# A change to a kernel

A Trainium2 kernel in Tile for eight cores. Each change is traced through the code before it is run; then its result is given, and at the end why.

## The inputs

From the reference program:

~~~python
D_MODEL = 1024
BATCH = 1
SEQ = 256
DEPTH = 2
HEAD_DIM = 64
MOBA_HEADS = 4
MOBA_BLOCK = 256
MOBA_TOPK = 3
SWA_Q_HEADS = 4
SWA_KV_HEADS = 2
SWA_WINDOW = 128
DIFF_HEADS = 4
DIFF_V_DIM = 2 * HEAD_DIM
A_Q = MOBA_HEADS * HEAD_DIM
B_Q = SWA_Q_HEADS * HEAD_DIM
B_KV = SWA_KV_HEADS * HEAD_DIM
C_QK = DIFF_HEADS * 2 * HEAD_DIM
C_V = DIFF_HEADS * DIFF_V_DIM
N_BRANCH = 3
SPLIT_SIZES = (A_Q, A_Q, A_Q, B_Q, B_KV, B_KV, C_QK, C_QK, C_V, N_BRANCH * D_MODEL)
IN_COLS = A_Q * 3 + B_Q + 2 * B_KV + 2 * C_QK + C_V + N_BRANCH * D_MODEL
D_FF = 2816
FFN_HALF = 0.5
ROPE_THETA = 10000.0
Q_BLOCK = 128
EPS = 1e-6
NEG = -1e30
kernel_name = "hybrid_moba_swa_diff_macaron"
_drawn_inputs = setup_float32
def setup_float32(seed: int = 0) -> dict:
    key = jax.random.key(0)
    ks = jax.random.split(key, 32)
    L, D, F, dh = DEPTH, D_MODEL, D_FF, HEAD_DIM
    def w(k, shape, fan_in):
        return jax.random.normal(k, shape, jnp.float32) * fan_in ** -0.5
    def gain(k, shape):
        return 1.0 + 0.02 * jax.random.normal(k, shape, jnp.float32)
    def small(k, shape, sc):
        return sc * jax.random.normal(k, shape, jnp.float32)
    return {
        "x": jax.random.normal(ks[0], (BATCH, SEQ, D), jnp.float32),
        "ffn1_norm": gain(ks[1], (L, D)),
        "ffn1_w_gate": w(ks[2], (L, D, F), D),
        "ffn1_w_up": w(ks[3], (L, D, F), D),
        "ffn1_w_down": w(ks[4], (L, F, D), F),
        "mix_norm": gain(ks[5], (L, D)),
        "w_in": w(ks[6], (L, D, IN_COLS), D),
        "moba_q_norm": gain(ks[7], (L, dh)),
        "moba_k_norm": gain(ks[8], (L, dh)),
        "swa_q_norm": gain(ks[9], (L, dh)),
        "swa_k_norm": gain(ks[10], (L, dh)),
        "swa_sinks": small(ks[11], (L, SWA_Q_HEADS), 0.5),
        "diff_q_norm": gain(ks[12], (L, dh)),
        "diff_k_norm": gain(ks[13], (L, dh)),
        "diff_lambda_q1": small(ks[14], (L, dh), 0.1),
        "diff_lambda_k1": small(ks[15], (L, dh), 0.1),
        "diff_lambda_q2": small(ks[16], (L, dh), 0.1),
        "diff_lambda_k2": small(ks[17], (L, dh), 0.1),
        "diff_subln": gain(ks[18], (L, DIFF_V_DIM)),
        "w_branch_a": w(ks[19], (L, A_Q, D), A_Q),
        "w_branch_b": w(ks[20], (L, B_Q, D), B_Q),
        "w_branch_c": w(ks[21], (L, C_V, D), C_V),
        "w_out": w(ks[22], (L, D, D), D),
        "ffn2_norm": gain(ks[23], (L, D)),
        "ffn2_w_gate": w(ks[24], (L, D, F), D),
        "ffn2_w_up": w(ks[25], (L, D, F), D),
        "ffn2_w_down": w(ks[26], (L, F, D), F),
    }
def setup_float32(seed=0):
    import zlib
    import numpy as np
    out = dict(_drawn_inputs(seed))
    spreads = {}
    factors = {'ffn1_norm': 3.959,
     'moba_q_norm': 8.0,
     'moba_k_norm': 8.0,
     'swa_q_norm': 8.0,
     'swa_k_norm': 8.0,
     'swa_sinks': 200.0,
     'diff_q_norm': 5.961,
     'diff_k_norm': 5.378,
     'diff_subln': 14.348,
     'ffn2_norm': 5.393}
    for name, (base, spread) in spreads.items():
        noise = np.random.default_rng([zlib.crc32(name.encode()), seed]).standard_normal(out[name].shape)
        drawn = base * np.exp(spread * noise) if base else spread * noise
        out[name] = __import__('jax').numpy.asarray(drawn.astype(out[name].dtype))
    for name, factor in factors.items():
        out[name] = (out[name] * factor).astype(out[name].dtype)
    return out
def setup_inputs():
    return {k: jnp.asarray(v).astype(jnp.bfloat16) for k, v in setup_float32(0).items()}
~~~

## The kernel

This version passes the check below.

~~~python
import math
import numpy as np
from concourse import mybir
import concourse.bass as bass
A = mybir.ActivationFunctionType
OP = mybir.AluOpType
AX = mybir.AxisListType
F32, F16, BF, I32 = mybir.dt.float32, mybir.dt.float16, mybir.dt.bfloat16, mybir.dt.int32
G = [list(range(8))]
CORES = ("core_a", "core_b", "hbm")
MAGIC = 1597463007.0
def input_shard_spec():
    s = {}
    for f in ("ffn1", "ffn2"):
        s[f + "_w_gate"] = (None, None, CORES)
        s[f + "_w_up"] = (None, None, CORES)
        s[f + "_w_down"] = (None, CORES, None)
    for b in "abc":
        s["w_branch_" + b] = (None, None, CORES)
    s["w_out"] = (None, CORES, None)
    return s
def _constants():
    pos = np.arange(256, dtype=np.float32)
    inv = (10000.0 ** (-np.arange(0, 64, 2, dtype=np.float32) / 64)).astype(np.float32)
    ang = pos[:, None] * inv[None]
    cs = np.stack([np.cos(ang), np.sin(ang)], 1).reshape(2, 128, 2, 32)
    cs = cs.transpose(1, 0, 2, 3).reshape(128, 128)
    uni = np.zeros((128, 128 + 128 + 64), np.float32)
    uni[:, 0:128] = np.eye(128)
    uni[:, 128:256] = cs
    uni[:, 256:320] = np.concatenate([np.eye(64), np.eye(64)], 0)
    per = np.zeros((8, 128, 64 + 16), np.float32)
    mask = np.zeros((8, 128, 2, 2, 256), np.float32)
    q = np.arange(128)[:, None]
    k = np.arange(256)[None]
    for c in range(8):
        swa, par = c >= 4, c % 2
        per[c, par * 64 + np.arange(64), np.arange(64)] = 1.0
        per[c, :, 64] = float(swa)
        per[c, :, 65] = float(not swa)
        per[c, 0:64, 66] = 1.0
        per[c, 64:, 67] = -1.0
        if swa:
            per[c, :, 68 + c - 4] = 1.0
        per[c, :, 72] = 0.0 if swa else -1e30
        for h in range(2):
            qa = h * 128 + q
            ok = (k <= qa) & ((qa - k < 128) if swa else True)
            mask[c, :, h, 0] = np.where(ok, 0.0, -1e30)
            qc = h * 128 + par * 64 + (q % 64)
            mask[c, :, h, 1] = np.where(k <= qc, 0.0, -1e30)
    return uni, per, mask.reshape(8, 128, 1024)
def kernel(tc, ins, outs):
    nc = tc.nc
    out = outs[0]
    V, S, GP, PE, SY = nc.vector, nc.scalar, nc.gpsimd, nc.tensor, nc.sync
    uni_np, per_np, mask_np = _constants()
    uni_d = nc.inline_tensor(uni_np, name="c_uni")
    per_d = nc.inline_tensor(per_np, name="c_per")
    mask_d = nc.inline_tensor(mask_np.astype(mybir.dt.np(BF)), name="c_mask")
    pid = SY.partition_id()
    x = ins["x"]
    pool = tc.sbuf_pool(name="w", bufs=1)
    wk = tc.sbuf_pool(name="wk", bufs=2)
    w1 = tc.sbuf_pool(name="w1", bufs=1)
    ps_a = tc.psum_pool(name="psa", bufs=3)
    ps_b = tc.psum_pool(name="psb", bufs=2)
    ps_c = tc.psum_pool(name="psc", bufs=3)
    with pool as pool, wk as wk, w1 as w1, ps_a as ps_a, ps_b as ps_b, ps_c as ps_c:
        def st(shape, dt, name):
            return pool.tile(shape, dt, name=name)
        uni = st([128, 320], F32, "uni")
        per = st([128, 80], F32, "per")
        xo = st([32, 1024], BF, "xo")
        grow = st([50, 128], BF, "grow")
        for h in range(2):
            SY.dma_start(out=xo[h * 16:(h + 1) * 16, :], in_=x[0, bass.ds(pid * 16 + h * 128, 16), :])
        SY.dma_start(out=uni[:], in_=uni_d[:, :])
        norms = ["ffn1_norm", "mix_norm", "ffn2_norm"]
        for i, n in enumerate(norms):
            S.dma_start(out=grow[i * 16:(i + 1) * 16, :], in_=ins[n][:, :].rearrange("l (c p) -> (l c) p", p=128))
        S.dma_start(out=grow[48:50, :], in_=ins["diff_subln"][:, :])
        SY.dma_start(out=per[:], in_=per_d[bass.ds(pid, 1), :, :].rearrange("o p f -> (o p) f"))
        W = [dict(), dict()]
        def load_ffn(l, f, split):
            w = W[l][f] = dict(
                g=st([128, 8, 384], BF, f"wg{l}{f}"),
                u=st([128, 8, 384], BF, f"wu{l}{f}"),
                d=st([128, 3, 1024], BF, f"wd{l}{f}"),
            )
            gd = ins[f + "_w_gate"][l].rearrange("(c p) n -> p c n", p=128)
            ud = ins[f + "_w_up"][l].rearrange("(c p) n -> p c n", p=128)
            dd = ins[f + "_w_down"][l]
            GP.memset(w["g"][:, :, 352:384], 0.0)
            GP.memset(w["u"][:, :, 352:384], 0.0)
            cuts = [(0, 128), (128, 256), (256, 352)] if split else [(0, 352)]
            for a, b in cuts:
                SY.dma_start(out=w["g"][:, :, a:b], in_=gd[:, :, a:b])
                SY.dma_start(out=w["u"][:, :, a:b], in_=ud[:, :, a:b])
            SY.dma_start(out=w["d"][:, 0:2, :], in_=dd[0:256, :].rearrange("(j p) n -> p j n", p=128))
            SY.dma_start(out=w["d"][0:96, 2, :], in_=dd[256:352, :])
        def load_mix(l):
            w = W[l]
            w["qkv"] = st([128, 8, 576], BF, f"wqkv{l}")
            w["gate"] = st([128, 8, 3, 128], BF, f"wgate{l}")
            w["bab"] = st([64, 8, 128], BF, f"wbab{l}")
            w["bc"] = st([128, 4, 128], BF, f"wbc{l}")
            w["out"] = st([128, 1024], BF, f"wo{l}")
            wi = ins["w_in"][l].rearrange("(c p) n -> p c n", p=128)
            hd = pid // 2
            swa = pid // 4
            srcs = [
                (0, 128, hd * 128 + 1280), (128, 128, hd * 128 + 1792),
                (256, 64, pid * 64 + swa * 512),
                (320, 64, pid * 64 * (1 - swa) + 256 + swa * (768 + (hd - 2) * 64)),
                (384, 64, pid * 64 * (1 - swa) + 512 + swa * (640 + (hd - 2) * 64)),
                (448, 128, hd * 128 + 2304),
            ]
            for o, n, s in srcs:
                SY.dma_start(out=w["qkv"][:, :, o:o + n], in_=wi[:, :, bass.ds(s, n)])
            for i in range(3):
                SY.dma_start(out=w["gate"][:, :, i, :], in_=wi[:, :, bass.ds(pid * 128 + 2816 + i * 1024, 128)])
            SY.dma_start(out=w["bab"][:, 0:4, :], in_=ins["w_branch_a"][l].rearrange("(r p) n -> p r n", p=64))
            SY.dma_start(out=w["bab"][:, 4:8, :], in_=ins["w_branch_b"][l].rearrange("(r p) n -> p r n", p=64))
            SY.dma_start(out=w["bc"][:], in_=ins["w_branch_c"][l].rearrange("(r p) n -> p r n", p=128))
            SY.dma_start(out=w["out"][:], in_=ins["w_out"][l])
        load_ffn(0, "ffn1", True)
        gb = st([128, 6, 2, 64], BF, "gb")
        for i, n in enumerate(["moba_q_norm", "moba_k_norm", "swa_q_norm", "swa_k_norm", "diff_q_norm", "diff_k_norm"]):
            S.dma_start(out=gb[:, i], in_=ins[n][:, :].partition_broadcast(128))
        lb = st([128, 4, 2, 64], BF, "lb")
        for i, n in enumerate(["q1", "k1", "q2", "k2"]):
            S.dma_start(out=lb[:, i], in_=ins["diff_lambda_" + n][:, :].partition_broadcast(128))
        sk = st([128, 2, 4], BF, "sk")
        S.dma_start(out=sk[:], in_=ins["swa_sinks"][:, :].partition_broadcast(128))
        maskb = st([128, 2, 2, 256], BF, "maskb")
        SY.dma_start(out=maskb[:].rearrange("p h m k -> p (h m k)"), in_=mask_d[bass.ds(pid, 1), :, :].rearrange("o p f -> (o p) f"))
        load_mix(0)
        load_ffn(0, "ffn2", False)
        load_ffn(1, "ffn1", False)
        load_mix(1)
        load_ffn(1, "ffn2", False)
        ident = {F32: uni[:, 0:128]}
        idt = st([128, 128], F16, "id16")
        V.tensor_copy(out=idt[:], in_=uni[:, 0:128])
        ident[F16] = idt[:]
        idb = st([128, 128], BF, "idb")
        V.tensor_copy(out=idb[:], in_=uni[:, 0:128])
        ones = st([128, 128], BF, "ones")
        V.memset(ones[:], 1.0)
        sel2 = st([128, 64], F32, "sel2")
        sel = {F32: per[:, 0:64]}
        gps = ps_c.tile([128, 512], F32, name="psc")
        PE.matmul(gps[:, 0:50], lhsT=grow[:], rhs=idb[0:50, 0:50], start=True, stop=True)
        gT = st([128, 50], F32, "gT")
        V.tensor_copy(out=gT[:], in_=gps[:, 0:50])
        xT = [st([128, 8, 16], F32, f"xT{h}") for h in range(2)]
        xps = ps_c.tile([128, 512], F32, name="psc")
        for c in range(8):
            PE.matmul(xps[:, c * 32:(c + 1) * 32], lhsT=xo[:, c * 128:(c + 1) * 128], rhs=idb[0:32, 0:32], start=True, stop=True)
        xv = xps[:, 0:256].rearrange("p (c h t) -> p c h t", c=8, h=2)
        for h in range(2):
            V.tensor_copy(out=xT[h][:], in_=xv[:, :, h, :])
        def rsqrt(ss, shape, scale, tag):
            v = wk.tile(shape, F32, name="rv_" + tag)
            y = wk.tile(shape, F32, name="ry_" + tag)
            t = wk.tile(shape, F32, name="rt_" + tag)
            V.tensor_scalar(out=v[:], in0=ss, scalar1=scale, scalar2=1e-6, op0=OP.mult, op1=OP.add)
            V.tensor_scalar(out=y[:].bitcast(I32), in0=v[:].bitcast(I32), scalar1=-0.5, scalar2=MAGIC, op0=OP.mult, op1=OP.add)
            for _ in range(2):
                V.scalar_tensor_tensor(out=t[:], in0=y[:], scalar=-0.5, in1=y[:], op0=OP.mult, op1=OP.mult)
                V.tensor_tensor(out=t[:], in0=t[:], in1=v[:], op=OP.mult)
                V.scalar_tensor_tensor(out=y[:], in0=t[:], scalar=1.5, in1=y[:], op0=OP.add, op1=OP.mult)
            return y
        cnt = [0]
        def uid():
            cnt[0] += 1
            return str(cnt[0])
        def gather(h, sends, dst_shapes, dts):
            dsts = [w1.tile([s[0], 8, s[1]], dt, name=f"ag{i}_{h}", tag=f"ag{i}_{h}") for i, (s, dt) in enumerate(zip(dst_shapes, dts))]
            with tc.collective(replica_groups=G, shared_outs=[d[:] for d in dsts], sems=1, stream=f"s{h}") as cc:
                (recv,) = cc.sems
                inc = 0
                for d, s in zip(dsts, sends):
                    inc += cc.remote_dma_broadcast_einops(d[:], s, remote_sem=recv, repeat="R p f -> S p R f")
                cc.wait_inc(recv, inc, acquire=[d[:] for d in dsts])
            return dsts
        def alltoall(h, send, F, dt):
            dst = w1.tile([128, 8, F], dt, name=f"aa{h}", tag=f"aa{h}")
            with tc.collective(replica_groups=G, shared_outs=[dst[:]], sems=1, stream=f"s{h}") as cc:
                (recv,) = cc.sems
                inc = cc.remote_dma_broadcast_einops(dst[:], send, remote_sem=recv, rearrange="R p S f -> S p R f")
                cc.wait_inc(recv, inc, acquire=[dst[:]])
            return dst
        def norm_gather(h, l, ni, hl, tmaj=False):
            sq = w1.tile([128, 8, 16], BF, name=f"sq{h}")
            V.tensor_tensor(out=sq[:], in0=xT[h][:], in1=xT[h][:], op=OP.mult)
            sp = ps_c.tile([128, 512], F32, name="psc")
            for c in range(8):
                PE.matmul(sp[:, 0:16], lhsT=ones[:], rhs=sq[:, c, :], start=(c == 0), stop=(c == 7))
            xg = w1.tile([128, 8, 16], F32, name=f"xg{h}")
            gcol = gT[:, ni * 16 + l * 8: ni * 16 + l * 8 + 8]
            V.tensor_tensor(out=xg[:], in0=xT[h][:], in1=gcol.unsqueeze(2).to_broadcast([128, 8, 16]), op=OP.mult)
            r = rsqrt(sp[:, 0:16], [128, 16], 1.0 / 1024, f"n{h}")
            rb = r[:].unsqueeze(1).to_broadcast([128, 8, 16])
            shp = [128, 16, 8] if tmaj else [128, 8, 16]
            hi = w1.tile(shp, F16, name=f"xhi{h}")
            ct = (lambda a: a[:].rearrange("p t c -> p c t")) if tmaj else (lambda a: a[:])
            if not hl:
                V.tensor_tensor(out=ct(hi), in0=xg[:], in1=rb, op=OP.mult)
                sends = [hi]
            else:
                xn = w1.tile([128, 8, 16], F32, name=f"xn{h}")
                lo = w1.tile(shp, F16, name=f"xlo{h}")
                V.tensor_tensor(out=xn[:], in0=xg[:], in1=rb, op=OP.mult)
                V.tensor_copy(out=ct(hi), in_=xn[:])
                V.tensor_tensor(out=ct(lo), in0=xn[:], in1=ct(hi), op=OP.subtract)
                sends = [hi, lo]
            d = gather(h, [s[:].rearrange("p a b -> p (a b)") for s in sends], [(128, 128)] * len(sends), [F16] * len(sends))
            if tmaj:
                return [t[:].rearrange("p r (t c) -> p (r t) c", c=8) for t in d]
            return [t[:].rearrange("p r (c t) -> p r c t", c=8) for t in d]
        def residual(h, lhs, rhs, KT, coef, hp):
            send = w1.tile([128, 8, 8, 16], F32 if hp else F16, name=f"send{h}", tag=f"send{h}")
            sv = send[:].rearrange("p r c t -> p c r t")
            for half in range(2):
                ps = ps_b.tile([128, 512], F32, name="psb")
                for cc_ in range(4):
                    c = half * 4 + cc_
                    for k in range(KT):
                        PE.matmul(ps[:, cc_ * 128:(cc_ + 1) * 128], lhsT=lhs(k, c), rhs=rhs(k), start=(k == 0), stop=(k == KT - 1))
                pv = ps[:].rearrange("p (c r t) -> p c r t", c=4, r=8)
                if half == 0:
                    S.activation(out=sv[:, 0:4], in_=pv, func=A.Copy)
                else:
                    V.tensor_copy(out=sv[:, 4:8], in_=pv)
            dst = alltoall(h, send[:].rearrange("p r c t -> p r (c t)"), 128, F32 if hp else F16)
            if hp:
                red = w1.tile([128, 128], F32, name=f"red{h}")
                V.tensor_reduce(out=red[:], in_=dst[:].rearrange("p s f -> p f s"), axis=AX.X, op=OP.add)
                rr = red[:]
            else:
                rp = ps_c.tile([128, 512], F32, name="psc")
                for s in range(8):
                    PE.matmul(rp[:, 0:128], lhsT=idt[:], rhs=dst[:, s, :], start=(s == 0), stop=(s == 7))
                rr = rp[:, 0:128]
            xf = xT[h][:].rearrange("p c t -> p (c t)")
            V.scalar_tensor_tensor(out=xf, in0=rr, scalar=coef, in1=xf, op0=OP.mult, op1=OP.add)
        def ffn_compute(h, l, f, xs, hp):
            w = W[l][f]
            hs = []
            for j in range(3):
                ps = ps_a.tile([128, 512], F32, name="psa")
                n = 128 if j < 2 else 96
                for i, m in enumerate("gu"):
                    o = ps[:, i * 128:(i + 1) * 128].rearrange("p (r t) -> p r t", r=8)
                    tot = 8 * len(xs)
                    k = 0
                    for c in range(8):
                        for xx in xs:
                            PE.matmul(o, lhsT=w[m][:, c, j * 128:(j + 1) * 128], rhs=xx[:, :, c, :], start=(k == 0), stop=(k == tot - 1))
                            k += 1
                th = wk.tile([128, 128], F32, name=f"th{j}")
                S.activation(out=th[:n], in_=ps[:n, 0:128], func=A.Tanh, scale=0.5)
                V.scalar_tensor_tensor(out=th[:n], in0=th[:n], scalar=1.0, in1=ps[:n, 0:128], op0=OP.add, op1=OP.mult)
                hh = wk.tile([128, 128], F16, name=f"h{j}")
                V.tensor_tensor(out=hh[:n], in0=th[:n], in1=ps[:n, 128:256], op=OP.mult)
                hs.append(hh)
            K = [128, 128, 96]
            residual(h, lambda k, c: w["d"][:K[k], k, c * 128:(c + 1) * 128], lambda k: hs[k][:K[k], :], 3, 0.25, hp)
        def ffn(l, f, ni, hl, hp):
            xs = [norm_gather(h, l, ni, hl) for h in range(2)]
            for h in range(2):
                ffn_compute(h, l, f, xs[h], hp)
        xs = [norm_gather(h, 0, 0, True) for h in range(2)]
        CG, SG = {}, {}
        coef, negsink, sinkv = [], [], []
        sflag, mflag = per[:, 64:65], per[:, 65:66]
        for l in range(2):
            g6 = st([128, 6, 64], F32, f"g6_{l}")
            for d, s in ((0, 4), (1, 4), (2, 5), (3, 5)):
                V.tensor_copy(out=g6[:, d], in_=gb[:, s, l])
            for d, m, s in ((4, 0, 2), (5, 1, 3)):
                V.tensor_scalar(out=g6[:, d], in0=gb[:, s, l], scalar1=sflag, scalar2=None, op0=OP.mult)
                V.scalar_tensor_tensor(out=g6[:, d], in0=gb[:, m, l], scalar=mflag, in1=g6[:, d], op0=OP.mult, op1=OP.add)
            for h in range(2):
                cg = CG[l, h] = st([128, 6, 2, 32], F16 if l else F32, f"cg{l}{h}")
                sg = SG[l, h] = st([128, 6, 2, 32], F16 if l else F32, f"sg{l}{h}")
                cos = uni[:, 128 + h * 64:128 + h * 64 + 32]
                sin = uni[:, 128 + h * 64 + 32:128 + h * 64 + 64]
                g4 = g6[:].rearrange("p g (a d) -> p g a d", a=2)
                for a in range(2):
                    V.tensor_tensor(out=cg[:, :, a], in0=g4[:, :, a], in1=cos.unsqueeze(1).to_broadcast([128, 6, 32]), op=OP.mult)
                    V.tensor_tensor(out=sg[:, :, a], in0=g4[:, :, 1 - a], in1=sin.unsqueeze(1).to_broadcast([128, 6, 32]), op=OP.mult)
                V.tensor_scalar(out=sg[:, :, 0], in0=sg[:, :, 0], scalar1=-1.0, scalar2=None, op0=OP.mult)
            li = 0.8 - 0.6 * math.exp(-0.3 * l)
            lp = st([128, 2, 64], F32, f"lp{l}")
            ls = st([128, 2], F32, f"ls{l}")
            for i in range(2):
                V.tensor_tensor(out=lp[:, i], in0=lb[:, 2 * i, l], in1=lb[:, 2 * i + 1, l], op=OP.mult)
            V.tensor_reduce(out=ls[:], in_=lp[:], axis=AX.X, op=OP.add)
            S.activation(out=ls[:], in_=ls[:], func=A.Exp)
            cf = st([128, 1], F32, f"cf{l}")
            V.scalar_tensor_tensor(out=cf[:], in0=ls[:, 0:1], scalar=li, in1=ls[:, 1:2], op0=OP.add, op1=OP.subtract)
            V.scalar_tensor_tensor(out=cf[:], in0=cf[:], scalar=per[:, 67:68], in1=per[:, 66:67], op0=OP.mult, op1=OP.add)
            coef.append(cf)
            s4 = st([128, 4], F32, f"s4{l}")
            sv = st([128, 1], F32, f"sv{l}")
            ns = st([128, 1], F32, f"ns{l}")
            V.tensor_tensor(out=s4[:], in0=sk[:, l], in1=per[:, 68:72], op=OP.mult)
            V.tensor_reduce(out=sv[:], in_=s4[:], axis=AX.X, op=OP.add)
            V.tensor_tensor(out=sv[:], in0=sv[:], in1=per[:, 72:73], op=OP.add)
            V.tensor_scalar(out=ns[:], in0=sv[:], scalar1=-1.0, scalar2=None, op0=OP.mult)
            negsink.append(ns)
            sinkv.append(sv)
        sel16 = st([128, 64], F16, "sel16")
        V.tensor_copy(out=sel16[:], in_=per[:, 0:64])
        sel[F16] = sel16[:]
        gsub = st([128, 2], F32, "gsub")
        for l in range(2):
            V.tensor_scalar(out=gsub[:, l:l + 1], in0=gT[:, 48 + l:49 + l], scalar1=0.2 + 0.6 * math.exp(-0.3 * l), scalar2=None, op0=OP.mult)
        def qkv(h, l, xs, hp, KT_):
            w = W[l]["qkv"]
            dt = F32 if hp else F16
            pq = ps_a.tile([128, 512], F32, name="psa")
            tot = 8 * len(xs)
            k = 0
            for c in range(8):
                for xx in xs:
                    PE.matmul(pq[:, 0:384], lhsT=xx[:, :, c], rhs=w[:, c, 0:384], start=(k == 0), stop=(k == tot - 1))
                    k += 1
            pv = ps_a.tile([128, 512], F32, name="psa")
            for c in range(8):
                PE.matmul(pv[:, 0:192], lhsT=xs[0][:, :, c], rhs=w[:, c, 384:576], start=(c == 0), stop=(c == 7))
            vt = KT_["v"][h]
            S.activation(out=vt[:], in_=pv[:, 0:192], func=A.Copy)
            q6 = pq[:, 0:384].rearrange("p (g a d) -> p g a d", g=6, a=2)
            sq = wk.tile([128, 6, 64], F32, name="qsq")
            S.activation(out=sq[:], in_=pq[:, 0:384].rearrange("p (g d) -> p g d", g=6), func=A.Square)
            ss = wk.tile([128, 6], F32, name="qss")
            V.tensor_reduce(out=ss[:], in_=sq[:], axis=AX.X, op=OP.add)
            t1 = wk.tile([128, 6, 2, 32], F32, name="qt1")
            t2 = wk.tile([128, 6, 2, 32], F32, name="qt2")
            V.tensor_tensor(out=t1[:], in0=q6, in1=CG[l, h][:], op=OP.mult)
            for a in range(2):
                V.tensor_tensor(out=t2[:, :, a], in0=q6[:, :, 1 - a], in1=SG[l, h][:, :, a], op=OP.mult)
            V.tensor_tensor(out=t1[:], in0=t1[:], in1=t2[:], op=OP.add)
            r = rsqrt(ss[:], [128, 6], 1.0 / 64, "q")
            qk = wk.tile([128, 384], dt, name=f"qk{l}")
            V.tensor_tensor(out=qk[:].rearrange("p (g d) -> p g d", g=6), in0=t1[:].rearrange("p g a d -> p g (a d)"),
                            in1=r[:].unsqueeze(2).to_broadcast([128, 6, 64]), op=OP.mult)
            pt = ps_c.tile([128, 512], F32, name="psc")
            PE.matmul(pt[:, 0:64], lhsT=qk[:, 0:128], rhs=sel[dt], start=True, stop=True)
            PE.matmul(pt[:, 64:192], lhsT=qk[:, 128:256], rhs=ident[dt], start=True, stop=True)
            PE.matmul(pt[0:64, 192:320], lhsT=qk[:, 256:320], rhs=ident[dt], start=True, stop=True)
            PE.matmul(pt[0:64, 320:448], lhsT=qk[:, 320:384], rhs=ident[dt], start=True, stop=True)
            qT = wk.tile([128, 192], dt, name=f"qT{l}")
            V.tensor_copy(out=qT[:, 0:64], in_=pt[:, 0:64])
            S.activation(out=KT_["kc"][:, h * 128:(h + 1) * 128], in_=pt[:, 64:192], func=A.Copy)
            V.tensor_copy(out=qT[0:64, 64:192], in_=pt[0:64, 192:320])
            S.activation(out=KT_["kab"][:, h * 128:(h + 1) * 128], in_=pt[0:64, 320:448], func=A.Copy)
            return qT
        def attention(h, l, qT, KT_):
            K = (h + 1) * 128
            kc, kab, vs = KT_["kc"], KT_["kab"], KT_["v"]
            psc_ = ps_a.tile([128, 512], F32, name="psa")
            psd_ = ps_a.tile([128, 512], F32, name="psa")
            PE.matmul(psc_[:, 0:K], lhsT=qT[0:64, 64:192], rhs=kab[:, 0:K], start=True, stop=False)
            PE.matmul(psc_[:, 0:K], lhsT=idb[:], rhs=maskb[:, h, 0, 0:K], start=False, stop=True)
            for m in range(2):
                sl = slice(64 * m, 64 * m + 64)
                PE.matmul(psd_[sl, 0:K], lhsT=qT[sl, 0:64], rhs=kc[sl, 0:K], start=True, stop=False, skip_group_check=True)
            PE.matmul(psd_[:, 0:K], lhsT=idb[:], rhs=maskb[:, h, 1, 0:K], start=False, stop=True, skip_group_check=True)
            st_ = wk.tile([128, 12], F32, name="ast")
            P = wk.tile([128, 2, 256], F16, name="P")
            for i, s in enumerate((psc_, psd_)):
                V.tensor_reduce(out=st_[:, i:i + 1], in_=s[:, 0:K], axis=AX.X, op=OP.max)
            V.tensor_scalar(out=st_[:, 2:3], in0=st_[:, 0:1], scalar1=-0.125, scalar2=negsink[l][:], op0=OP.mult, op1=OP.min)
            V.tensor_scalar(out=st_[:, 3:4], in0=st_[:, 1:2], scalar1=-0.125, scalar2=None, op0=OP.mult)
            for i, s in enumerate((psc_, psd_)):
                S.activation(out=P[:, i, 0:K], in_=s[:, 0:K], func=A.Exp, scale=0.125, bias=st_[:, 2 + i:3 + i], accum_out=st_[:, 4 + i:5 + i])
            S.activation(out=st_[:, 6:7], in_=sinkv[l][:], func=A.Exp, bias=st_[:, 2:3])
            V.tensor_tensor(out=st_[:, 4:5], in0=st_[:, 4:5], in1=st_[:, 6:7], op=OP.add)
            V.reciprocal(out=st_[:, 8:10], in_=st_[:, 4:6])
            V.tensor_tensor(out=st_[:, 9:10], in0=st_[:, 9:10], in1=coef[l][:], op=OP.mult)
            D = wk.tile([128, 192], F16, name="D")
            V.tensor_scalar(out=D[:, 0:128], in0=uni[:, 0:128], scalar1=st_[:, 8:9], scalar2=None, op0=OP.mult)
            V.tensor_scalar(out=D[:, 128:192], in0=uni[:, 256:320], scalar1=st_[:, 9:10], scalar2=None, op0=OP.mult)
            pa = ps_c.tile([128, 512], F32, name="psc")
            for kt in range(h + 1):
                ks = slice(kt * 128, kt * 128 + 128)
                PE.matmul(pa[:, kt * 192:kt * 192 + 128], lhsT=P[:, 0, ks], rhs=D[:, 0:128], start=True, stop=True)
                PE.matmul(pa[:, kt * 192 + 128:kt * 192 + 192], lhsT=P[:, 1, ks], rhs=D[:, 128:192], start=True, stop=True)
            aT = wk.tile([128, 384], F16, name="aT")
            V.tensor_copy(out=aT[:, 0:(h + 1) * 192], in_=pa[:, 0:(h + 1) * 192])
            po = ps_c.tile([128, 512], F32, name="psc")
            for kt in range(h + 1):
                PE.matmul(po[:, 0:64], lhsT=vs[kt][:, 64:192], rhs=aT[:, kt * 192 + 128:kt * 192 + 192], start=(kt == 0), stop=(kt == h))
            for kt in range(h + 1):
                PE.matmul(po[0:64, 64:192], lhsT=vs[kt][:, 0:64], rhs=aT[:, kt * 192:kt * 192 + 128], start=(kt == 0), stop=(kt == h))
            oab = wk.tile([64, 128], F16, name="oab")
            S.activation(out=oab[:], in_=po[0:64, 64:192], func=A.Copy)
            osq = wk.tile([128, 64], BF, name="osq")
            S.activation(out=osq[:], in_=po[:, 0:64], func=A.Square)
            pss = ps_c.tile([128, 512], F32, name="psc")
            PE.matmul(pss[:, 0:64], lhsT=ones[:], rhs=osq[:], start=True, stop=True)
            r = rsqrt(pss[:, 0:64], [128, 64], 1.0 / 128, "o")
            oc = wk.tile([128, 64], F16, name="oc")
            V.scalar_tensor_tensor(out=oc[:], in0=po[:, 0:64], scalar=gsub[:, l:l + 1], in1=r[:], op0=OP.mult, op1=OP.mult)
            return gather(h, [oc[:], oab[:]], [(128, 64), (64, 128)], [F16, F16])
        def gates(h, l, xs):
            w = W[l]["gate"]
            pg = ps_a.tile([128, 512], F32, name="psa")
            for i in range(3):
                o = pg[:, i * 128:(i + 1) * 128]
                for c in range(8):
                    PE.matmul(o, lhsT=w[:, c, i, :], rhs=xs[0][:, :, c], start=(c == 0), stop=(c == 7))
            tg = w1.tile([128, 384], F32, name=f"tg{h}")
            S.activation(out=tg[:], in_=pg[:, 0:384], func=A.Tanh, scale=0.5)
            return tg
        def merge(h, l, od, tg):
            oc, oab = od
            w = W[l]
            py = ps_a.tile([128, 512], F32, name="psa")
            for i in range(2):
                for r in range(4):
                    PE.matmul(py[:, i * 128:(i + 1) * 128], lhsT=w["bab"][:, i * 4 + r, :], rhs=oab[:, i * 4 + r, :], start=(r == 0), stop=(r == 3))
            for r in range(4):
                PE.matmul(py[:, 256:384].rearrange("p (a t) -> p a t", a=2), lhsT=w["bc"][:, r, :], rhs=oc[:, 2 * r:2 * r + 2, :], start=(r == 0), stop=(r == 3))
            V.scalar_tensor_tensor(out=tg[:], in0=tg[:], scalar=1.0, in1=py[:, 0:384], op0=OP.add, op1=OP.mult)
            V.tensor_tensor(out=tg[:, 0:128], in0=tg[:, 0:128], in1=tg[:, 128:256], op=OP.add)
            mg = wk.tile([128, 128], F16, name="mg")
            V.tensor_tensor(out=mg[:], in0=tg[:, 0:128], in1=tg[:, 256:384], op=OP.add)
            residual(h, lambda k, c: w["out"][:, c * 128:(c + 1) * 128], lambda k: mg[:], 1, 0.5, False)
        for l in range(2):
            hp = l == 0
            if l:
                xs = [norm_gather(h, l, 0, False) for h in range(2)]
            for h in range(2):
                ffn_compute(h, l, "ffn1", xs[h], hp)
            xs = [norm_gather(h, l, 1, hp, True) for h in range(2)]
            dt = F32 if hp else F16
            KT_ = dict(kc=st([128, 256], dt, f"kc{l}"), kab=st([64, 256], dt, f"kab{l}"),
                       v=[st([128, 192], F16, f"v{l}{h}") for h in range(2)])
            ods, tgs = [], []
            for h in range(2):
                qT = qkv(h, l, xs[h], hp, KT_)
                tgs.append(gates(h, l, xs[h]))
                ods.append(attention(h, l, qT, KT_))
            for h in range(2):
                merge(h, l, ods[h], tgs[h])
            xs = [norm_gather(h, l, 2, False) for h in range(2)]
            for h in range(2):
                ffn_compute(h, l, "ffn2", xs[h], False)
        for h in range(2):
            ob = w1.tile([128, 128], BF, name=f"ob{h}")
            V.tensor_copy(out=ob[:], in_=xT[h][:].rearrange("p c t -> p (c t)"))
            (od,) = gather(h, [ob[:]], [(128, 128)], [BF])
            ov = od[:].rearrange("p r (c t) -> p r c t", c=8)
            of = w1.tile([128, 1024], BF, name=f"of{h}", tag=f"send{h}")
            ot = w1.tile([128, 8, 128], BF, name=f"ot{h}", tag=f"aa{h}")
            V.tensor_copy(out=ot[:].rearrange("p c (r t) -> p r c t", r=8), in_=ov)
            for i in range(2):
                pf = ps_b.tile([128, 512], F32, name="psb")
                for c in range(4):
                    PE.matmul(pf[:, c * 128:(c + 1) * 128], lhsT=ot[:, i * 4 + c, :], rhs=idb[:], start=True, stop=True)
                if i:
                    V.tensor_copy(out=of[:, i * 512:(i + 1) * 512], in_=pf[:])
                else:
                    S.activation(out=of[:, i * 512:(i + 1) * 512], in_=pf[:], func=A.Copy)
            SY.dma_start(out=out[0, h * 128:(h + 1) * 128, :], in_=of[:])
~~~

## The check

Each version is built for the chip and then run in the instruction-level simulator with its race detector on. The run must end, and the outputs must be finite and agree with the reference within bounds. A version can fail by a data race, a semaphore race, a deadlock, NaN or inf, wrong values, a read of memory that it has not written, or a refusal by the build. The simulator fills memory that was never written with NaN and refuses most reads of bytes that still belong to an earlier tile. Tile gives a tile its slot at its first write; tiles of one tag take their slots in the order in which the code first writes them, while other ready work may be reordered; a deadlock over slots is found when the kernel is built. The race detector takes semaphore waits and drains, with what follows from them, as order. Queue order serves between TensorE's matmuls and transposes, except in the row-tile case below; on another engine it does not order a compute instruction's write after an earlier compute instruction's read, whatever the distance. It also counts as data races, when nothing orders them, two engines on one PSUM bank and 32-partition quadrant, reads included; two matmuls from different row tiles of one tiling mode into one bank and quadrant; and two Pool instructions in which different Q7 cores both read or both write the same 16 partitions, the cores being counted from each operand's start partition. A wait on an engine's compute instruction covers its earlier compute instructions. Most reads of SBUF or PSUM bytes last written under another tensor's name are refused, padding included.

## Change 1, to the kernel above

~~~diff
--- before.py
+++ after.py
@@ -25,10 +25,11 @@
     ang = pos[:, None] * inv[None]
     cs = np.stack([np.cos(ang), np.sin(ang)], 1).reshape(2, 128, 2, 32)
     cs = cs.transpose(1, 0, 2, 3).reshape(128, 128)
-    uni = np.zeros((128, 128 + 128 + 64), np.float32)
+    uni = np.zeros((128, 128 + 128 + 64 + 64), np.float32)
     uni[:, 0:128] = np.eye(128)
     uni[:, 128:256] = cs
     uni[:, 256:320] = np.concatenate([np.eye(64), np.eye(64)], 0)
+    uni[:, 320:352], uni[:, 352:384] = -cs[:, 32:64], -cs[:, 96:128]
     per = np.zeros((8, 128, 64 + 16), np.float32)
     mask = np.zeros((8, 128, 2, 2, 256), np.float32)
     q = np.arange(128)[:, None]
@@ -59,6 +60,7 @@
     per_d = nc.inline_tensor(per_np, name="c_per")
     mask_d = nc.inline_tensor(mask_np.astype(mybir.dt.np(BF)), name="c_mask")
     pid = SY.partition_id()
+    S.preload_act_table_set("natural_log_exp_and_others")
     x = ins["x"]
     pool = tc.sbuf_pool(name="w", bufs=1)
     wk = tc.sbuf_pool(name="wk", bufs=2)
@@ -69,7 +71,7 @@
     with pool as pool, wk as wk, w1 as w1, ps_a as ps_a, ps_b as ps_b, ps_c as ps_c:
         def st(shape, dt, name):
             return pool.tile(shape, dt, name=name)
-        uni = st([128, 320], F32, "uni")
+        uni = st([128, 384], F32, "uni")
         per = st([128, 80], F32, "per")
         xo = st([32, 1024], BF, "xo")
         grow = st([50, 128], BF, "grow")
@@ -82,6 +84,15 @@
         S.dma_start(out=grow[48:50, :], in_=ins["diff_subln"][:, :])
         SY.dma_start(out=per[:], in_=per_d[bass.ds(pid, 1), :, :].rearrange("o p f -> (o p) f"))
         W = [dict(), dict()]
+        issued = []
+        FLY = 3
+        def wload(out, in_, fly=FLY):
+            d = SY.dma_start(out=out, in_=in_)
+            if fly and len(issued) >= fly:
+                tc.add_manual_dep(d.ins, issued[-fly].ins.name,
+                                  mybir.DependencyInfo(mybir.DependencyClass.Sync, mybir.DependencyReason.DATA),
+                                  reason="weight loads in flight")
+            issued.append(d)
         def load_ffn(l, f, split):
             w = W[l][f] = dict(
                 g=st([128, 8, 384], BF, f"wg{l}{f}"),
@@ -93,12 +104,13 @@
             dd = ins[f + "_w_down"][l]
             GP.memset(w["g"][:, :, 352:384], 0.0)
             GP.memset(w["u"][:, :, 352:384], 0.0)
-            cuts = [(0, 128), (128, 256), (256, 352)] if split else [(0, 352)]
-            for a, b in cuts:
-                SY.dma_start(out=w["g"][:, :, a:b], in_=gd[:, :, a:b])
-                SY.dma_start(out=w["u"][:, :, a:b], in_=ud[:, :, a:b])
-            SY.dma_start(out=w["d"][:, 0:2, :], in_=dd[0:256, :].rearrange("(j p) n -> p j n", p=128))
-            SY.dma_start(out=w["d"][0:96, 2, :], in_=dd[256:352, :])
+            fly = 0 if split else FLY
+            for m, src in (("g", gd), ("u", ud)):
+                for a in (0, 4):
+                    wload(w[m][:, a:a + 4, 0:352], src[:, a:a + 4, :], fly)
+            for j in range(2):
+                wload(w["d"][:, j, :], dd[j * 128:(j + 1) * 128, :], fly)
+            wload(w["d"][0:96, 2, :], dd[256:352, :], fly)
         def load_mix(l):
             w = W[l]
             w["qkv"] = st([128, 8, 576], BF, f"wqkv{l}")
@@ -117,13 +129,16 @@
                 (448, 128, hd * 128 + 2304),
             ]
             for o, n, s in srcs:
-                SY.dma_start(out=w["qkv"][:, :, o:o + n], in_=wi[:, :, bass.ds(s, n)])
+                for a in ((0, 4) if n > 64 else (0,)):
+                    b = a + 4 if n > 64 else 8
+                    wload(w["qkv"][:, a:b, o:o + n], wi[:, a:b, bass.ds(s, n)])
             for i in range(3):
-                SY.dma_start(out=w["gate"][:, :, i, :], in_=wi[:, :, bass.ds(pid * 128 + 2816 + i * 1024, 128)])
-            SY.dma_start(out=w["bab"][:, 0:4, :], in_=ins["w_branch_a"][l].rearrange("(r p) n -> p r n", p=64))
-            SY.dma_start(out=w["bab"][:, 4:8, :], in_=ins["w_branch_b"][l].rearrange("(r p) n -> p r n", p=64))
-            SY.dma_start(out=w["bc"][:], in_=ins["w_branch_c"][l].rearrange("(r p) n -> p r n", p=128))
-            SY.dma_start(out=w["out"][:], in_=ins["w_out"][l])
+                for a in (0, 4):
+                    wload(w["gate"][:, a:a + 4, i, :], wi[:, a:a + 4, bass.ds(pid * 128 + 2816 + i * 1024, 128)])
+            wload(w["bab"][:, 0:4, :], ins["w_branch_a"][l].rearrange("(r p) n -> p r n", p=64))
+            wload(w["bab"][:, 4:8, :], ins["w_branch_b"][l].rearrange("(r p) n -> p r n", p=64))
+            wload(w["bc"][:], ins["w_branch_c"][l].rearrange("(r p) n -> p r n", p=128))
+            wload(w["out"][:], ins["w_out"][l])
         load_ffn(0, "ffn1", True)
         gb = st([128, 6, 2, 64], BF, "gb")
         for i, n in enumerate(["moba_q_norm", "moba_k_norm", "swa_q_norm", "swa_k_norm", "diff_q_norm", "diff_k_norm"]):
@@ -161,17 +176,21 @@
         xv = xps[:, 0:256].rearrange("p (c h t) -> p c h t", c=8, h=2)
         for h in range(2):
             V.tensor_copy(out=xT[h][:], in_=xv[:, :, h, :])
+        eps = st([128, 1], F32, "eps")
+        V.memset(eps[:], 1e-6)
         def rsqrt(ss, shape, scale, tag):
-            v = wk.tile(shape, F32, name="rv_" + tag)
             y = wk.tile(shape, F32, name="ry_" + tag)
-            t = wk.tile(shape, F32, name="rt_" + tag)
-            V.tensor_scalar(out=v[:], in0=ss, scalar1=scale, scalar2=1e-6, op0=OP.mult, op1=OP.add)
-            V.tensor_scalar(out=y[:].bitcast(I32), in0=v[:].bitcast(I32), scalar1=-0.5, scalar2=MAGIC, op0=OP.mult, op1=OP.add)
-            for _ in range(2):
-                V.scalar_tensor_tensor(out=t[:], in0=y[:], scalar=-0.5, in1=y[:], op0=OP.mult, op1=OP.mult)
-                V.tensor_tensor(out=t[:], in0=t[:], in1=v[:], op=OP.mult)
-                V.scalar_tensor_tensor(out=y[:], in0=t[:], scalar=1.5, in1=y[:], op0=OP.add, op1=OP.mult)
+            S.activation(out=y[:], in_=ss, func=A.Ln, scale=scale, bias=eps[:])
+            S.activation(out=y[:], in_=y[:], func=A.Exp, scale=-0.5)
             return y
+        def sigmoid(z, n, tag):
+            zc = wk.tile([128, n], F32, name="zc" + tag)
+            sg = wk.tile([128, n], F32, name="sg" + tag)
+            V.tensor_scalar(out=zc[:], in0=z, scalar1=-60.0, scalar2=None, op0=OP.max)
+            S.activation(out=sg[:], in_=zc[:], func=A.Exp, scale=-1.0)
+            S.activation(out=sg[:], in_=sg[:], func=A.Ln, bias=1.0)
+            S.activation(out=sg[:], in_=sg[:], func=A.Exp, scale=-1.0)
+            return zc, sg
         cnt = [0]
         def uid():
             cnt[0] += 1
@@ -194,7 +213,7 @@
             return dst
         def norm_gather(h, l, ni, hl, tmaj=False):
             sq = w1.tile([128, 8, 16], BF, name=f"sq{h}")
-            V.tensor_tensor(out=sq[:], in0=xT[h][:], in1=xT[h][:], op=OP.mult)
+            S.activation(out=sq[:], in_=xT[h][:], func=A.Square)
             sp = ps_c.tile([128, 512], F32, name="psc")
             for c in range(8):
                 PE.matmul(sp[:, 0:16], lhsT=ones[:], rhs=sq[:, c, :], start=(c == 0), stop=(c == 7))
@@ -248,26 +267,30 @@
             V.scalar_tensor_tensor(out=xf, in0=rr, scalar=coef, in1=xf, op0=OP.mult, op1=OP.add)
         def ffn_compute(h, l, f, xs, hp):
             w = W[l][f]
-            hs = []
-            for j in range(3):
+            tot = 8 * len(xs)
+            def proj(m, js):
                 ps = ps_a.tile([128, 512], F32, name="psa")
-                n = 128 if j < 2 else 96
-                for i, m in enumerate("gu"):
+                for i, j in enumerate(js):
                     o = ps[:, i * 128:(i + 1) * 128].rearrange("p (r t) -> p r t", r=8)
-                    tot = 8 * len(xs)
                     k = 0
                     for c in range(8):
                         for xx in xs:
                             PE.matmul(o, lhsT=w[m][:, c, j * 128:(j + 1) * 128], rhs=xx[:, :, c, :], start=(k == 0), stop=(k == tot - 1))
                             k += 1
-                th = wk.tile([128, 128], F32, name=f"th{j}")
-                S.activation(out=th[:n], in_=ps[:n, 0:128], func=A.Tanh, scale=0.5)
-                V.scalar_tensor_tensor(out=th[:n], in0=th[:n], scalar=1.0, in1=ps[:n, 0:128], op0=OP.add, op1=OP.mult)
-                hh = wk.tile([128, 128], F16, name=f"h{j}")
-                V.tensor_tensor(out=hh[:n], in0=th[:n], in1=ps[:n, 128:256], op=OP.mult)
-                hs.append(hh)
+                return ps[:, 0:128 * len(js)]
+            hs, acts = [], []
+            for js in ((0, 1), (2,)):
+                g = proj("g", js)
+                gc, sg = sigmoid(g, 128 * len(js), f"f{len(js)}")
+                V.tensor_tensor(out=gc[:], in0=gc[:], in1=sg[:], op=OP.mult)
+                acts.append(gc)
+            for js, a in zip(((0, 1), (2,)), acts):
+                u = proj("u", js)
+                hh = wk.tile([128, 128 * len(js)], F16, name=f"h{len(js)}")
+                V.tensor_tensor(out=hh[:], in0=a[:], in1=u, op=OP.mult)
+                hs += [hh[:, i * 128:(i + 1) * 128] for i in range(len(js))]
             K = [128, 128, 96]
-            residual(h, lambda k, c: w["d"][:K[k], k, c * 128:(c + 1) * 128], lambda k: hs[k][:K[k], :], 3, 0.25, hp)
+            residual(h, lambda k, c: w["d"][:K[k], k, c * 128:(c + 1) * 128], lambda k: hs[k][:K[k], :], 3, 0.5, hp)
         def ffn(l, f, ni, hl, hp):
             xs = [norm_gather(h, l, ni, hl) for h in range(2)]
             for h in range(2):
@@ -279,20 +302,21 @@
         for l in range(2):
             g6 = st([128, 6, 64], F32, f"g6_{l}")
             for d, s in ((0, 4), (1, 4), (2, 5), (3, 5)):
-                V.tensor_copy(out=g6[:, d], in_=gb[:, s, l])
+                GP.tensor_copy(out=g6[:, d], in_=gb[:, s, l])
+            g6t = st([128, 2, 64], F32, f"g6t{l}")
             for d, m, s in ((4, 0, 2), (5, 1, 3)):
-                V.tensor_scalar(out=g6[:, d], in0=gb[:, s, l], scalar1=sflag, scalar2=None, op0=OP.mult)
-                V.scalar_tensor_tensor(out=g6[:, d], in0=gb[:, m, l], scalar=mflag, in1=g6[:, d], op0=OP.mult, op1=OP.add)
+                GP.tensor_scalar(out=g6[:, d], in0=gb[:, s, l], scalar1=sflag, scalar2=None, op0=OP.mult)
+                GP.tensor_scalar(out=g6t[:, d - 4], in0=gb[:, m, l], scalar1=mflag, scalar2=None, op0=OP.mult)
+            GP.tensor_tensor(out=g6[:, 4:6], in0=g6[:, 4:6], in1=g6t[:], op=OP.add)
             for h in range(2):
                 cg = CG[l, h] = st([128, 6, 2, 32], F16 if l else F32, f"cg{l}{h}")
                 sg = SG[l, h] = st([128, 6, 2, 32], F16 if l else F32, f"sg{l}{h}")
                 cos = uni[:, 128 + h * 64:128 + h * 64 + 32]
-                sin = uni[:, 128 + h * 64 + 32:128 + h * 64 + 64]
+                sin = (uni[:, 320 + h * 32:352 + h * 32], uni[:, 128 + h * 64 + 32:128 + h * 64 + 64])
                 g4 = g6[:].rearrange("p g (a d) -> p g a d", a=2)
                 for a in range(2):
-                    V.tensor_tensor(out=cg[:, :, a], in0=g4[:, :, a], in1=cos.unsqueeze(1).to_broadcast([128, 6, 32]), op=OP.mult)
-                    V.tensor_tensor(out=sg[:, :, a], in0=g4[:, :, 1 - a], in1=sin.unsqueeze(1).to_broadcast([128, 6, 32]), op=OP.mult)
-                V.tensor_scalar(out=sg[:, :, 0], in0=sg[:, :, 0], scalar1=-1.0, scalar2=None, op0=OP.mult)
+                    GP.tensor_tensor(out=cg[:, :, a], in0=g4[:, :, a], in1=cos.unsqueeze(1).to_broadcast([128, 6, 32]), op=OP.mult)
+                    GP.tensor_tensor(out=sg[:, :, a], in0=g4[:, :, 1 - a], in1=sin[a].unsqueeze(1).to_broadcast([128, 6, 32]), op=OP.mult)
             li = 0.8 - 0.6 * math.exp(-0.3 * l)
             lp = st([128, 2, 64], F32, f"lp{l}")
             ls = st([128, 2], F32, f"ls{l}")
@@ -415,9 +439,7 @@
                 o = pg[:, i * 128:(i + 1) * 128]
                 for c in range(8):
                     PE.matmul(o, lhsT=w[:, c, i, :], rhs=xs[0][:, :, c], start=(c == 0), stop=(c == 7))
-            tg = w1.tile([128, 384], F32, name=f"tg{h}")
-            S.activation(out=tg[:], in_=pg[:, 0:384], func=A.Tanh, scale=0.5)
-            return tg
+            return sigmoid(pg[:, 0:384], 384, f"g{h}")[1]
         def merge(h, l, od, tg):
             oc, oab = od
             w = W[l]
@@ -427,11 +449,11 @@
                     PE.matmul(py[:, i * 128:(i + 1) * 128], lhsT=w["bab"][:, i * 4 + r, :], rhs=oab[:, i * 4 + r, :], start=(r == 0), stop=(r == 3))
             for r in range(4):
                 PE.matmul(py[:, 256:384].rearrange("p (a t) -> p a t", a=2), lhsT=w["bc"][:, r, :], rhs=oc[:, 2 * r:2 * r + 2, :], start=(r == 0), stop=(r == 3))
-            V.scalar_tensor_tensor(out=tg[:], in0=tg[:], scalar=1.0, in1=py[:, 0:384], op0=OP.add, op1=OP.mult)
+            V.tensor_tensor(out=tg[:], in0=tg[:], in1=py[:, 0:384], op=OP.mult)
             V.tensor_tensor(out=tg[:, 0:128], in0=tg[:, 0:128], in1=tg[:, 128:256], op=OP.add)
             mg = wk.tile([128, 128], F16, name="mg")
             V.tensor_tensor(out=mg[:], in0=tg[:, 0:128], in1=tg[:, 256:384], op=OP.add)
-            residual(h, lambda k, c: w["out"][:, c * 128:(c + 1) * 128], lambda k: mg[:], 1, 0.5, False)
+            residual(h, lambda k, c: w["out"][:, c * 128:(c + 1) * 128], lambda k: mg[:], 1, 1.0, False)
         for l in range(2):
             hp = l == 0
             if l:
~~~

### Trace

1. The hunks, in order.
- `_constants`: `uni` grows from 320 to 384 columns. Columns 320:352 and 352:384 hold negated sines.
- `S.preload_act_table_set(...)` is added on ScalarE.
- The SBUF tile `uni` becomes `[128, 384]` F32.
- `wload` adds a manual Sync edge from weight load n-3 to load n. `load_ffn` and `load_mix` are recut.
- `rsqrt` becomes Ln and Exp. It drops tags `rv_*` and `rt_*` and adds the tile `eps`.
- `sigmoid` is new, with `wk` tags `zc*` and `sg*`.
- The square in `norm_gather` moves to ScalarE.
- `ffn_compute` is regrouped by j pairs, with `wk` tags `h2` and `h1`. The coefficient goes from 0.25 to 0.5.
- The rope tables move to GpSimd, with new tiles `g6t{l}`.
- `gates` returns a `wk` tile in place of the `w1` tile `tg{h}`. In `merge` the coefficient becomes 1.0.

2. Sine columns. `cs` reshaped to 128 columns is cos h0 0:32, sin h0 32:64, cos h1 64:96, sin h1 96:128. For h=1, `uni[:, 320 + h * 32:352 + h * 32]` is 352:384, which holds `-cs[:, 96:128]`. The removed multiply by -1.0 acted on `sg[:, :, 0]`, and `sin[0]` is the negated one. The DMA `uni[:]` from `uni_d[:, :]` covers all 384 columns. Closed.

3. Loads. For the first FFN `fly` is 0, so seven loads go out with no edge and are appended to `issued`. In `load_mix(0)` the first load depends on `issued[-3]`, the fifth of those seven. Each edge points to an earlier DMA on the same issuing engine, so no cycle can form from these edges. Coverage: chunks 0:4 and 4:8 of columns 0:352, with 352:384 from `GP.memset`. `d` gets j=0, j=1 and 96 rows of j=2. For qkv, n=128 gives two halves and n=64 one full range `0:8`. All bytes read are written.

4. `sigmoid`. The value max(z, -60) makes `exp(-zc)` at most about 1.1e26, finite in F32. In exact arithmetic Ln(1+e) is at most 60 and the last Exp gives the sigmoid. The product `gc * sg` is silu. The old code made 2·silu·u with 0.25, the new silu·u with 0.5. In `merge`, (tanh+1) was twice the sigmoid with 0.5, now 1.0. Both scales agree. The immediate `bias=1.0` is a constant operand; the Trainium skill allows immediate or `[128,1]` bias for ACTIVATE.

5. Does group `(2,)` read unwritten rows? `lhsT=w[m][:, c, 256:384]` has 128 columns, the last 32 zeroed, so PSUM rows 96:127 are 0 and all 128 rows are written. `hs[2][:96]` is what the down matmul takes. Closed by `K = [128, 128, 96]`.

6. PSUM slots. `ps_a` has three. `ffn_compute` writes g01, g2, u01, u2 in order. g01 is freed after the `max` on VectorE, which reads nothing later, so u2 can take its slot. Within a bank each group opens and closes before the next on TensorE. In `gates`, `pg` is freed after the same `max`. No hold cycle.

7. `rsqrt`. `ss` is PSUM or SBUF and `eps` is memset before its first read. The in-place second activation reads `y` on the same engine, with Tile's semaphore. The result is exp(-0.5·ln(v)); the skill lists up to 165 ULP for exp, about 2e-5. The old two Newton steps were near 5e-6. No clear value fault.

8. GpSimd. All operands are in SBUF and start at partition 0, so core k touches the same 16 partitions in every operand. `g6[:, 4:6]` is written by two `tensor_scalar` calls, then added in place; each core reads only its own partitions. F16 outputs occur only for l=1. No PSUM operand. No fault.

9. Space, since `wk` has `bufs=2` and four tiles of 1536 bytes are new there. Bytes per partition, each tile rounded up to 32:
- Pool `w`, weights: 4 × 18432 + 2 × 20480 = 114688.
- `uni` 1536, `per` 320, `xo` 2048, `grow` 256, `gb` 1536, `lb` 1024, `sk` 32, `maskb` 2048: 8800.
- `id16`, `idb`, `ones`, `sel2` 1024, `gT` 224, `xT` 1024, `eps` 32: 2304.
- Per layer `g6` 1536, `g6t` 512, `lp` 512 and five small tiles 160: 5440 for two.
- `cg` and `sg`: 6144 + 3072 = 9216. `sel16` and `gsub`: 160. `kc`, `kab`, `v`: 4608.
- Pool `w` total: 145216.

10. Pool `wk`, one buffer:
- `ry_*`: 416.
- `zc`/`sg` for f2 2048, f1 1024, g0 and g1 4 × 1536 = 6144: 9216.
- `h2`, `h1`: 768. `qsq`, `qss`, `qt1`, `qt2`: 4640. `qk0`, `qk1`, `qT0`, `qT1`: 3456.
- `ast`, `P`, `D`, `aT`, `oab`, `osq`, `oc`, `mg`: 3008.
- Sum 21504, times two 43008.

Pool `w1`: `sq`, `xg`, `xhi`, `xn`, `xlo` 3584; `ag0`, `ag1` for two halves 8192; `aa` 8192; `send` 8192; `red` 1024; `ob` 512. The tiles `of` and `ot` ride on `send` and `aa`. Sum 29696.

11. The total is 145216 + 43008 + 29696 = 217920 bytes. On the Trainium skill's SBUF page, trn2 has 224 KiB active per partition less 16 KiB of descriptor scratch, about 208 KiB or 212992. The excess is 4928 bytes. Leaving out `sel2`, which is never written, it is still 4672.

12. Does the same sum contradict the passing code? Before: pool `w` lacks 256 of `uni`, `eps` 32 and `g6t` 1024, giving 143904. One `wk` buffer had `rv`/`ry`/`rt` 1248, `th` 1536 and `h` 768 in place of 10400, giving 14656, doubled 29312. `w1` had `tg` 3072 more, 32768. The total is 205984, which fits with 7008 to spare. The old kernel also shares `send{h}` and `aa{h}` with `of` and `ot`; unshared they would add 8192 and reach 214176, just over the same limit. The count is consistent with the constant.

13. Can tags avoid both slots? `zcg0` and `sgg0` are each written in layers 0 and 1, and every pool stays open to the end, so nothing printed returns the space. The growth is mainly 13696 in `wk`, from the gate tiles moved out of a one-buffer pool into a two-buffer one.

14. Weighing: arithmetic, ordering, slots and indices close. The SBUF total exceeds the usable size by about 4.6 to 4.8 KiB, on every schedule and before any instruction runs. What stays open is the exact limit the builder applies. The forecast is a refusal for lack of SBUF space.

Verdict before the run: the build refuses it (chance of passing: 27 in 100).

### Result

The version was refused by the build.

~~~text
ValueError: Not enough space for pool "w1" with 29 kb per partition, max_allocated=0 in MemoryType.SB. There was 24.03125 kb per partition left
Pool allocated at kernel.py:79
~~~

## Trying a fix

Steps 11 and 13 found this. Pool "w1" asks for 29 kb, step 10's 29696 bytes, with 24.03125 kb left: 5088 bytes short. A repair must free that much; giving the gate tiles of `sigmoid` one buffer in `w1` returns 6144 and keeps the rewrite.

~~~diff
--- before.py
+++ after.py
@@ -184,7 +184,7 @@
             S.activation(out=y[:], in_=y[:], func=A.Exp, scale=-0.5)
             return y
-        def sigmoid(z, n, tag):
-            zc = wk.tile([128, n], F32, name="zc" + tag)
-            sg = wk.tile([128, n], F32, name="sg" + tag)
+        def sigmoid(z, n, tag, tp=wk):
+            zc = tp.tile([128, n], F32, name="zc" + tag)
+            sg = tp.tile([128, n], F32, name="sg" + tag)
             V.tensor_scalar(out=zc[:], in0=z, scalar1=-60.0, scalar2=None, op0=OP.max)
             S.activation(out=sg[:], in_=zc[:], func=A.Exp, scale=-1.0)
@@ -440,5 +440,5 @@
                 for c in range(8):
                     PE.matmul(o, lhsT=w[:, c, i, :], rhs=xs[0][:, :, c], start=(c == 0), stop=(c == 7))
-            return sigmoid(pg[:, 0:384], 384, f"g{h}")[1]
+            return sigmoid(pg[:, 0:384], 384, f"g{h}", w1)[1]
         def merge(h, l, od, tg):
             oc, oab = od
~~~

`wk` shrinks by 12288 bytes, so 36896 are left for `w1`, which now needs 35840; 1056 remain. Each gate tag has one slot, written once per layer: the layer 0 `sgg0` is released after `merge`, before layer 1 needs it, as `tg0` was, so no slot cycle arises. The refusal stopped the first run before any simulation, so a hidden fault in values, ordering or the manual edges is the main risk. Chance of passing: 85 in 100.

The patched version passed the check.

The pass confirms that the freed space suffices; the patched version was not run on a chip. The patch cures the fault for the check and gives up the gate tiles' second buffers. In `gates`, clamping into `sg` and dropping `zc` would free 6144 bytes instead; no run tested that. "written once per layer" is false of `sgg0`: three activations and `merge` write it; it is allocated once per layer.

## Why change 1 failed

The rule is in the pool declarations, and the limit is on the Trainium skill's SBUF page: in this kernel a pool costs `bufs` times the sum of its tags, and about 208 KiB per partition is usable. The base kernel fitted because its pools come to 205984 bytes, in which the gate tiles, one `tg{h}` of 1536 bytes per half in the one-buffer `w1`, cost 3072. Change 1 keeps two gate tiles per half in the two-buffer `wk`, which cost 12288. With the other new tiles the total grows by 11936 bytes.

On a chip. The build refuses this version, so no program exists and nothing reaches a chip.

The trace in hindsight. Steps 9 and 10 and the total in step 11 decided it and hold: they count every pool with its buffers.

Step 11, "The excess is 4928 bytes": the message gives 5088. Step 14, "about 4.6 to 4.8 KiB": it is 4.97 KiB.

Step 13, "mainly 13696 in `wk`, from the gate tiles moved out of a one-buffer pool": of the 13696, the gate `sg` tiles replacing `tg` account for 6144. The gate `zc` tiles are new, another 6144. The FFN tiles, less the dropped `rsqrt` tags, make up the remaining 1408.

By the printed shapes the builder's limit is near 212832, 160 bytes below 208 KiB, if `sel2` takes space. Step 12's spare of 7008 then becomes 6848, and the patched version has about 1056 to spare.

To carry over. When a change adds tiles, moves a tile into a pool with more buffers, or names tiles per half so that they do not share a tag, add up every SBUF pool that is open at the same time (where, as here, all tiles are in pools and none sets its own `bufs` or `offset`, each as `bufs` times the sum of its tags) and compare with the usable 208 KiB, leaving some bytes of margin.
